# A change to a kernel

A Trainium2 kernel in Tile for eight cores. Each change is traced through the code before it is run; then its result is given, and at the end why.

## The inputs

From the reference program:

~~~python
D_MODEL = 2048
BATCH = 1
SEQ = 256
DEPTH = 2
CONV_DIM = D_MODEL // 2
CONV_GROUPS = 8
CONV_GROUP_DIM = CONV_DIM // CONV_GROUPS
CONV_WIDTH = 31
CONV_PAD = (CONV_WIDTH - 1) // 2
SGU_DIM = D_MODEL // 2
SGU_HEADS = 8
SGU_HEAD_DIM = SGU_DIM // SGU_HEADS
CHUNK = 128
IN_DIM = 2 * CONV_DIM + 2 * SGU_DIM
MIX_DIM = CONV_DIM + SGU_DIM
FNET_GROUPS = 8
FNET_GROUP_DIM = D_MODEL // FNET_GROUPS
D_FF = ((8 * D_MODEL + 3 * 256 - 1) // (3 * 256)) * 256
N_EVEN = (DEPTH + 1) // 2
N_ODD = DEPTH // 2
RMS_EPS = 1e-6
LN_EPS = 1e-5
kernel_name = "hybrid_conv_sgu_fnet_encoder"
_first_inputs = setup_float32
_narrow_inputs = setup_float32
~~~

The reference program's inputs, by name, type and shape, before any split over the cores:

~~~text
x: bfloat16 [1, 256, 2048]
mix_norm_g: bfloat16 [2, 2048]
ffn_norm_g: bfloat16 [2, 2048]
final_norm_g: bfloat16 [2048]
ab_w_in: bfloat16 [1, 2048, 4096]
conv_dw_w: bfloat16 [1, 31, 1024]
conv_dw_b: bfloat16 [1, 1024]
conv_ln_g: bfloat16 [1, 1024]
conv_ln_b: bfloat16 [1, 1024]
sgu_ln_g: bfloat16 [1, 1024]
sgu_ln_b: bfloat16 [1, 1024]
sgu_w: bfloat16 [1, 8, 128, 128]
sgu_b: bfloat16 [1, 8, 128]
ab_w_out: bfloat16 [1, 2048, 2048]
fnet_w_out: bfloat16 [1, 2048, 2048]
fnet_b_out: bfloat16 [1, 2048]
ffn_w_gate: bfloat16 [2, 2048, 5632]
ffn_w_up: bfloat16 [2, 2048, 5632]
ffn_w_down: bfloat16 [2, 5632, 2048]
~~~

## The kernel

This version passes the check below. Lines that stand in the diff are not repeated here, as marked.

~~~python
import ml_dtypes
import numpy as np
import concourse.bass as bass
from concourse import mybir
AF = mybir.ActivationFunctionType
OP = mybir.AluOpType
AX = mybir.AxisListType
BF = mybir.dt.bfloat16
F32 = mybir.dt.float32
PSUM = bass.MemoryType.PSUM
G8 = [list(range(8))]
RMS_EPS = 1e-6
LN_EPS = 1e-5
D = 2048
FS = 704
def input_shard_spec():
    m = ("core_a", "core_b", "hbm")
    return {
        "conv_dw_w": (None, None, m),
        "conv_dw_b": (None, m),
        "conv_ln_g": (None, m),
        "conv_ln_b": (None, m),
        "sgu_ln_g": (None, m),
        "sgu_ln_b": (None, m),
        "sgu_w": (None, m, None, None),
        "sgu_b": (None, m, None),
        "ab_w_out": (None, None, m),
        "fnet_w_out": (None, None, m),
        "fnet_b_out": (None, m),
        "ffn_w_gate": (None, None, m),
        "ffn_w_up": (None, None, m),
        "ffn_w_down": (None, m, None),
    }
def _tables():
    ident = np.eye(128)
    center = 0.5 * (np.eye(128) - 1.0 / 128)
    n = np.arange(256)
    ang = 2 * np.pi * np.outer(n, n) / 256
    c, s = np.cos(ang) / 16, np.sin(ang) / 16
    dft = np.concatenate([c, s, -s], axis=1).reshape(2, 128, 768).transpose(1, 0, 2)
    return (
        np.concatenate([ident, center], axis=1).astype(ml_dtypes.bfloat16),
        np.ascontiguousarray(dft).astype(ml_dtypes.bfloat16),
    )
def kernel(tc, ins, outs):
    nc = tc.nc
    ins = {k: v[tuple(slice(None) for _ in v.shape)] for k, v in ins.items()}
    PE, ACT, DVE, POOL, SP = nc.tensor, nc.scalar, nc.vector, nc.gpsimd, nc.sync
    out = outs[0][0]
    x = ins["x"][0]
    t_id, t_dft = _tables()
    d_id = nc.inline_tensor(t_id, "tab_id")
    d_dft = nc.inline_tensor(t_dft, "tab_dft")
    pid = SP.partition_id()
    import contextlib
    with contextlib.ExitStack() as es:
        def pool(name, **kw):
            return es.enter_context(tc.tile_pool(name=name, bufs=1, **kw))
        cst = pool("cst")
        wts = pool("wts")
        act = pool("act")
        rcv = pool("rcv")
        tmp = es.enter_context(tc.tile_pool(name="tmp", bufs=2))
        pm = es.enter_context(tc.tile_pool(name="pm", bufs=6, space=PSUM))
        pq = es.enter_context(tc.tile_pool(name="pq", bufs=2, space=PSUM))
        def mmps(name="mm"):
# ... lines 67 to 142 stand in the diff
            ("x1a", [128, 8, 256], BF), ("x1b", [128, 8, 256], BF), ("f0a", [128, 8, 1], F32), ("f0b", [128, 8, 1], F32),
            ("p0a", [128, 8, 256], BF), ("p0b", [128, 8, 256], BF), ("m1", [128, 8, 2], F32),
            ("f1a", [128, 8, 1], F32), ("f1b", [128, 8, 1], F32),
            ("oa", [128, 8, 258], BF), ("ob", [128, 8, 258], BF),
        ):
            R[name] = rcv.tile(shape, dt, name="r_" + name)
        extra = {"fya": "yc", "fyb": "ys", "x3a": "x1a", "x3b": "x1b", "p1a": "p0a", "p1b": "p0b"}
        cc = es.enter_context(tc.collective(
            replica_groups=G8, shared_outs=[t[:] for t in R.values()], sems=len(R) + len(extra)))
        sem = dict(zip([*R, *extra], cc.sems))
        for k, v in extra.items():
            R[k] = R[v]
        def xchg(name, src, kind="repeat"):
            pat = "R p f -> S p R f" if kind == "repeat" else "R p S f -> S p R f"
            inc = cc.remote_dma_broadcast_einops(R[name][:], src, remote_sem=sem[name], **{kind: pat})
            cc.wait_inc(sem[name], inc, acquire=[R[name][:]])
# ... lines 159 to 234 stand in the diff
                PE.matmul(ps[:, 0:256], lhsT=wi[g][:, k, :], rhs=xT[:, k, :], start=(k == 0), stop=(k == 15))
# ... lines 236 to 244 stand in the diff
                PE.matmul(pv[:, h * 128:(h + 1) * 128], lhsT=xT[:, k, h * 128:(h + 1) * 128], rhs=wi[3][:, k, :],
                          start=(k == 0), stop=(k == 15))
# ... lines 247 to 284 stand in the diff
        sm = act.tile([128, 2], F32, name="sm2")
        DVE.tensor_tensor(out=sm[:], in0=ss[:, 0:2], in1=ss[:, 0:2], op=OP.mult)
        sv = act.tile([128, 2], F32, name="sv")
# ... lines 288 to 320 stand in the diff
            DVE.tensor_scalar(s[:], s[:], 1.0 / D, RMS_EPS, OP.mult, OP.add)
            rsqrt(o, s[:])
        def r_bcast(name):
            r = tmp.tile([128, 1], F32, name="rr")
            stat_r(r[:], name, 1)
            dg = tmp.tile([128, 128], F32, name="dgf")
            DVE.tensor_scalar(dg[:], ident, r[:], None, OP.mult)
            ps = smps()
            PE.matmul(ps[:, 0:128], lhsT=ones[:], rhs=dg[:], start=True, stop=True)
# ... lines 330 to 383 stand in the diff
                        ms = [q * 2 + j, 8 + q * 2 + j]
                        for b, m in zip(banks, ms):
                            for k in range(5):
                                PE.matmul(b[:, j * 128:(j + 1) * 128], lhsT=wdm[k][:, m * 128:(m + 1) * 128],
                                          rhs=hT[:, h, k, :], start=(k == 0), stop=False)
                        for i, b in enumerate(banks):
# ... lines 390 to 435 stand in the diff
                n = 0
                for t in range(2):
                    for part in range(2):
                        PE.matmul(ps[:, m * 128:(m + 1) * 128],
                                  lhsT=uv[:, t, part * 256 + m * 128:part * 256 + (m + 1) * 128],
                                  rhs=dft[:, t, part * 512 + h * 128:part * 512 + (h + 1) * 128],
# ... lines 442 to 481 stand in the diff
            s = tmp.tile([128, 1], F32, name="fs")
            DVE.tensor_reduce(s[:], ro[:, :, 256:258], axis=AX.XY, op=OP.add)
            DVE.tensor_scalar(s[:], s[:], 1.0 / D, RMS_EPS, OP.mult, OP.add)
            rf = tmp.tile([128, 1], F32, name="rf")
            rsqrt(rf[:], s[:])
            ot = tmp.tile([128, 8, 256], BF, name="ot", tag="big")
            DVE.tensor_scalar(ot[:, 0:5, :], ro[:, 0:5, 0:256], rf[:], None, OP.mult)
            ACT.activation(ot[:, 5:8, :], ro[:, 5:8, 0:256], AF.Copy, scale=rf[:])
            SP.dma_start(out=out[h * 128:(h + 1) * 128, :], in_=ot[:].rearrange("p r f -> p (r f)"))
~~~

## The check

Each version is built for the chip and then run in the instruction-level simulator with its race detector on. The run must end, and the outputs must be finite and agree with the reference within bounds. A version can fail by a data race, a semaphore race, a deadlock, NaN or inf, wrong values, a read of memory that it has not written, or a refusal by the build. The simulator fills memory that was never written with NaN and refuses most reads of bytes that still belong to an earlier tile. Tile gives a tile its slot at its first write; tiles of one tag take their slots in the order in which the code first writes them, while other ready work may be reordered; a deadlock over slots is found when the kernel is built.

## Change 1, to the kernel above

~~~diff
--- before.py
+++ after.py
@@ -67,76 +67,82 @@
             return pm.tile([128, 512], F32, name=name, tag="mm")
         def smps(name="sm"):
             return pq.tile([128, 512], F32, name=name, tag="sm")
+        es.enter_context(tc.manual_schedule())
+        dep_info = mybir.DependencyInfo(mybir.DependencyClass.Sync, mybir.DependencyReason.DATA)
+        gate = [None]
+        def load(o, i):
+            d = SP.dma_start(out=o, in_=i)
+            if gate[0] is not None:
+                tc.add_manual_dep(d.ins, gate[0].ins.name, dep_info, reason="exchange first")
+            return d
         xh = [act.tile([128, D], BF, name=f"xh{h}", tag=f"pm{h}") for h in range(2)]
         idt = cst.tile([128, 256], BF, name="idt")
-        rows = cst.tile([64, 128], BF, name="rows")
+        rowa = cst.tile([47, 128], BF, name="rowa")
+        rowb = cst.tile([13, 128], BF, name="rowb")
+        row1 = cst.tile([1, 768], BF, name="row1")
+        sw = cst.tile([128, 128], BF, name="sw")
+        ACT.dma_start(out=rowa[0:16], in_=ins["mix_norm_g"][0].rearrange("(n p) -> n p", p=128))
+        ACT.dma_start(out=rowa[16:47], in_=ins["conv_dw_w"][0])
+        SP.dma_start(out=idt[:], in_=d_id[:])
         for h in range(2):
             SP.dma_start(out=xh[h][:], in_=x[h * 128:(h + 1) * 128, :])
-        ACT.dma_start(out=idt[:], in_=d_id[:])
         ident, center = idt[:, 0:128], idt[:, 128:256]
-        pa = ACT.partition_id()
-        r16 = lambda ap: ap.rearrange("(n p) -> n p", p=128)
-        ACT.dma_start(out=rows[0:16], in_=r16(ins["mix_norm_g"][0]))
-        ACT.dma_start(out=rows[31:62], in_=ins["conv_dw_w"][0])
         wi = [wts.tile([128, 16, 128], BF, name=f"wi{g}", tag=f"wi{g}") for g in range(4)]
         wsrc = ins["ab_w_in"][0].rearrange("(n p) f -> p n f", p=128)
-        for g in (1, 0, 3, 2):
+        def load_wi(g):
             for hh in range(2):
-                SP.dma_start(
-                    out=wi[g][:, hh * 8:hh * 8 + 8, :],
-                    in_=wsrc[:, hh * 8:hh * 8 + 8, bass.ds(pid * 128 + 1024 * g, 128)])
-        ACT.dma_start(out=rows[16:18], in_=ins["mix_norm_g"][1:2, bass.ds(pa * 256, 256)].rearrange("a (n p) -> (a n) p", p=128))
-        ACT.dma_start(out=rows[18:20], in_=ins["ffn_norm_g"][0:1, bass.ds(pa * 256, 256)].rearrange("a (n p) -> (a n) p", p=128))
-        ACT.dma_start(out=rows[20:22], in_=ins["ffn_norm_g"][1:2, bass.ds(pa * 256, 256)].rearrange("a (n p) -> (a n) p", p=128))
-        ACT.dma_start(out=rows[22:24], in_=ins["fnet_b_out"][0].rearrange("(n p) -> n p", p=128))
-        ACT.dma_start(out=rows[24:26], in_=ins["final_norm_g"][0:256].rearrange("(n p) -> n p", p=128))
-        ACT.dma_start(out=rows[26:27], in_=ins["conv_dw_b"])
-        ACT.dma_start(out=rows[27:28], in_=ins["conv_ln_g"])
-        ACT.dma_start(out=rows[28:29], in_=ins["conv_ln_b"])
-        ACT.dma_start(out=rows[29:30], in_=ins["sgu_ln_g"])
-        ACT.dma_start(out=rows[30:31], in_=ins["sgu_ln_b"])
-        sw = cst.tile([128, 128], BF, name="sw")
-        ACT.dma_start(out=sw[:], in_=ins["sgu_w"][0, 0])
-        row1 = cst.tile([1, 512], BF, name="row1")
-        ACT.dma_start(out=row1[:, 0:128], in_=ins["sgu_b"][0])
-        ACT.dma_start(out=row1[:, 128:256], in_=ins["sgu_ln_b"])
+                load(wi[g][:, hh * 8:hh * 8 + 8, :],
+                     wsrc[:, hh * 8:hh * 8 + 8, bass.ds(pid * 128 + 1024 * g, 128)])
+        own = lambda ap: ap[:, bass.ds(pid * 256, 256)].rearrange("a (n p) -> (a n) p", p=128)
+        load_wi(1)
+        load(sw[:], ins["sgu_w"][0, 0])
+        load(row1[:, 0:128], ins["sgu_b"][0])
+        load(row1[:, 128:256], ins["sgu_ln_b"])
+        load_wi(0)
+        load(rowb[6:7], ins["conv_dw_b"])
+        load(rowb[7:8], ins["conv_ln_g"])
+        load(rowb[8:9], ins["conv_ln_b"])
+        load(rowb[9:10], ins["sgu_ln_g"])
+        load_wi(3)
+        load(rowb[0:2], own(ins["mix_norm_g"][1:2]))
+        load(rowb[2:4], own(ins["ffn_norm_g"][0:1]))
+        load(rowb[4:6], own(ins["ffn_norm_g"][1:2]))
+        load_wi(2)
         fg = ins["final_norm_g"].rearrange("(a d) -> a d", a=1)
-        ACT.dma_start(out=row1[:, 256:512], in_=fg[:, bass.ds(pa * 256, 256)])
+        load(row1[:, 256:512], fg[:, bass.ds(pid * 256, 256)])
+        load(row1[:, 512:768], ins["fnet_b_out"])
+        load(rowb[10:13], ins["conv_dw_w"][0, 0:3])
         xo = act.tile([128, 2, 256], BF, name="xo")
-        ACT.dma_start(out=xo[:], in_=x.rearrange("(h p) f -> p h f", p=128)[:, :, bass.ds(pa * 256, 256)])
+        load(xo[:], x.rearrange("(h p) f -> p h f", p=128)[:, :, bass.ds(pid * 256, 256)])
+        def load_sq(w, key):
+            for hh in range(2):
+                load(w[:, hh * 8:hh * 8 + 8, :],
+                     ins[key][0].rearrange("(n p) f -> p n f", p=128)[:, hh * 8:hh * 8 + 8, :])
         wo = wts.tile([128, 16, 256], BF, name="wo")
-        for hh in range(2):
-            SP.dma_start(out=wo[:, hh * 8:hh * 8 + 8, :],
-                         in_=ins["ab_w_out"][0].rearrange("(n p) f -> p n f", p=128)[:, hh * 8:hh * 8 + 8, :])
-        def load_gu(l):
-            w = wts.tile([128, 16, 2 * FS], BF, name=f"gu{l}", tag="gu")
-            srcs = [ins[k][l].rearrange("(n p) f -> p n f", p=128) for k in ("ffn_w_gate", "ffn_w_up")]
-            for j, s in enumerate(srcs):
-                for lo, hi in ((0, 256), (256, 640)):
-                    for hh in range(2):
-                        SP.dma_start(out=w[:, hh * 8:hh * 8 + 8, j * 640 + lo:j * 640 + hi], in_=s[:, hh * 8:hh * 8 + 8, lo:hi])
-            for j, s in enumerate(srcs):
-                SP.dma_start(out=w[:, :, 1280 + 64 * j:1344 + 64 * j], in_=s[:, :, 640:704])
-            return w
-        def load_d(l):
-            w = [wts.tile([128, D], BF, name=f"wd{l}_{k}", tag=f"wi{k}" if l == 1 and k < 4 else f"wd{l}_{k}") for k in range(5)]
-            wt = wts.tile([128, D // 2], BF, name=f"wdt{l}")
+        load_sq(wo, "ab_w_out")
+        gus, wds = {}, {}
+        for l in range(2):
+            gus[l] = (wts.tile([128, 16, 2, 256], BF, name=f"gua{l}", tag="gua"),
+                      wts.tile([128, 16, 2, 448], BF, name=f"gub{l}", tag="gub"))
+            wds[l] = ([wts.tile([128, D], BF, name=f"wd{l}_{k}", tag=f"wi{k}" if l == 1 and k < 4 else f"wd{l}_{k}") for k in range(5)],
+                      wts.tile([128, D // 2], BF, name=f"wdt{l}"))
+        def load_gu(l, lo, hi, js=(0, 1), hhs=(0, 1)):
+            for j in js:
+                s = ins[("ffn_w_gate", "ffn_w_up")[j]][l].rearrange("(n p) f -> p n f", p=128)
+                for hh in hhs:
+                    k = slice(hh * 8, hh * 8 + 8)
+                    o = gus[l][0][:, k, j, lo:hi] if hi <= 256 else gus[l][1][:, k, j, lo - 256:hi - 256]
+                    load(o, s[:, k, lo:hi])
+        def load_d(l, ks, tail=True):
             s = ins["ffn_w_down"][l]
-            for k in range(5):
-                SP.dma_start(out=w[k][:], in_=s[k * 128:(k + 1) * 128, :])
-            SP.dma_start(out=wt[0:64, :], in_=s[640:704, 0:1024])
-            SP.dma_start(out=wt[64:128, :], in_=s[640:704, 1024:2048])
-            return w, wt
-        gu0 = load_gu(0)
-        wd0 = load_d(0)
+            for k in ks:
+                load(wds[l][0][k][:], s[k * 128:(k + 1) * 128, :])
+            if tail:
+                load(wds[l][1][0:64, :], s[640:704, 0:1024])
+                load(wds[l][1][64:128, :], s[640:704, 1024:2048])
+        load_gu(0, 0, 256, js=(0,))
         dft = cst.tile([128, 2, 768], BF, name="dft")
-        SP.dma_start(out=dft[:], in_=d_dft[:])
         wf = wts.tile([128, 16, 256], BF, name="wf")
-        for hh in range(2):
-            SP.dma_start(out=wf[:, hh * 8:hh * 8 + 8, :],
-                         in_=ins["fnet_w_out"][0].rearrange("(n p) f -> p n f", p=128)[:, hh * 8:hh * 8 + 8, :])
-        wd1 = load_d(1)
-        gu1 = load_gu(1)
         R = {}
         for name, shape, dt in (
             ("yc", [128, 8, 256], BF), ("ys", [128, 8, 256], BF), ("sst", [128, 8, 4], F32),
@@ -159,76 +165,60 @@
         ones = cst.tile([128, 128], F32, name="ones")
         onesb = cst.tile([128, 128], BF, name="onesb")
         nhalf = cst.tile([128, 4], F32, name="nhalf")
-        POOL.memset(ones[:], 1.0)
-        POOL.memset(onesb[:], 1.0)
-        POOL.memset(nhalf[:], -0.5)
         ypad = act.tile([128, 286], BF, name="ypad")
-        POOL.memset(ypad[:], 0.0)
+        DVE.memset(ones[:], 1.0)
+        DVE.memset(onesb[:], 1.0)
+        DVE.memset(nhalf[:], -0.5)
+        DVE.memset(ypad[:], 0.0)
         dum = cst.tile([1, 8], F32, name="dum")
-        ACT.activation(dum[:], nhalf[0:1, 0:4].broadcast_to([1, 8]) if False else ones[0:1, 0:8], AF.Gelu)
+        ACT.activation(dum[:], ones[0:1, 0:8], AF.Gelu)
+        def rsqrt(o, v):
+            POOL.tensor_tensor(out=o, in0=v, in1=nhalf[:, 0:v.shape[-1]], op=OP.pow)
         psc = smps()
-        PE.matmul(psc[:, 0:62], lhsT=rows[0:62, :], rhs=ident[0:62, 0:62], start=True, stop=True)
-        col = cst.tile([128, 62], F32, name="col")
-        DVE.tensor_copy(col[:], psc[:, 0:62])
-        def rsqrt(o, v):
-            n = v.shape[-1]
-            POOL.tensor_tensor(out=o, in0=v, in1=nhalf[:, 0:n], op=OP.pow)
+        PE.matmul(psc[:, 0:47], lhsT=rowa[:], rhs=ident[0:47, 0:47], start=True, stop=True)
+        cola = cst.tile([128, 47], F32, name="cola")
+        colt = cst.tile([128, 31], BF, name="colt")
+        DVE.tensor_copy(cola[:], psc[:, 0:47])
+        DVE.tensor_copy(colt[:], psc[:, 16:47])
+        cm = act.tile([128, 31, 128], BF, name="cm")
+        def build_cm(lo, hi):
+            n = hi - lo
+            DVE.tensor_tensor(out=cm[:, lo:hi, :], in0=center.unsqueeze(1).broadcast_to([128, n, 128]),
+                              in1=colt[:, lo:hi].unsqueeze(2).broadcast_to([128, n, 128]), op=OP.mult)
+        build_cm(0, 8)
         xT = act.tile([128, 16, 256], BF, name="xT")
         st0 = act.tile([128, 2], F32, name="st0")
         rs0 = act.tile([128, 2], F32, name="rs0")
         v0 = act.tile([128, 2], F32, name="v0")
+        psT = {}
         for h in range(2):
             jk = tmp.tile([128, D], BF, name="jk", tag="big")
-            if h == 0:
-                ACT.activation(jk[:], xh[h][:], AF.Square, accum_out=st0[:, h:h + 1])
-            else:
-                DVE.scalar_tensor_tensor(jk[:], xh[h][:], 1.0, xh[h][:], OP.mult, OP.mult, accum_out=st0[:, h:h + 1])
-            DVE.tensor_scalar(v0[:, h:h + 1], st0[:, h:h + 1], 1.0 / D, RMS_EPS, OP.mult, OP.add)
-            rsqrt(rs0[:, h:h + 1], v0[:, h:h + 1])
-            dg = tmp.tile([128, 128], BF, name="dg")
-            DVE.tensor_scalar(dg[:], ident, rs0[:, h:h + 1], None, OP.mult)
+            ACT.activation(jk[:], xh[h][:], AF.Square, accum_out=st0[:, h:h + 1])
+        for h in range(2):
             for b in range(4):
-                ps = mmps()
+                ps = psT[h, b] = mmps()
                 for j in range(4):
                     PE.matmul(ps[:, j * 128:(j + 1) * 128], lhsT=xh[h][:, (b * 4 + j) * 128:(b * 4 + j + 1) * 128],
-                              rhs=dg[:], start=True, stop=True)
-                if b % 2 == 0:
+                              rhs=ident, start=True, stop=True)
+                if (h, b) in ((1, 2), (1, 3)):
+                    for j in range(4):
+                        ACT.activation(xT[:, b * 4 + j, h * 128:(h + 1) * 128], ps[:, j * 128:(j + 1) * 128],
+                                       AF.Copy, scale=cola[:, b * 4 + j:b * 4 + j + 1])
+                else:
                     DVE.tensor_tensor(
                         out=xT[:, b * 4:b * 4 + 4, h * 128:(h + 1) * 128],
                         in0=ps[:].rearrange("p (a b) -> p a b", a=4),
-                        in1=col[:, b * 4:b * 4 + 4].unsqueeze(2).broadcast_to([128, 4, 128]), op=OP.mult)
-                else:
-                    for j in range(4):
-                        ACT.activation(xT[:, b * 4 + j, h * 128:(h + 1) * 128], ps[:, j * 128:(j + 1) * 128],
-                                       AF.Copy, scale=col[:, b * 4 + j:b * 4 + j + 1])
-        cm = act.tile([128, 31, 128], BF, name="cm")
-        for k in range(31):
-            (POOL if k % 3 else DVE).tensor_scalar(cm[:, k, :], center, col[:, 31 + k:32 + k], None, OP.mult)
-        psb = smps()
-        bcol = cst.tile([128, 1], BF, name="bcol")
-        DVE.tensor_scalar(bcol[:], col[:, 26:27], 2.0, None, OP.mult)
-        PE.matmul(psb[0:1, 0:128], lhsT=bcol[:], rhs=center, start=True, stop=True)
-        brow = cst.tile([1, 128], BF, name="brow")
-        DVE.tensor_copy(brow[:], psb[0:1, 0:128])
-        pst = smps()
-        PE.matmul(pst[:, 0:128], lhsT=sw[:], rhs=ident, start=True, stop=True)
-        swT = cst.tile([128, 128], BF, name="swT")
-        DVE.tensor_copy(swT[:], pst[:, 0:128])
-        pss = smps()
-        PE.matmul(pss[0:1, 0:128], lhsT=onesb[:, 0:1], rhs=swT[:], start=True, stop=True)
-        srow = cst.tile([1, 128], F32, name="srow")
-        DVE.tensor_copy(srow[:], pss[0:1, 0:128])
-        lbrow = cst.tile([1, 128], F32, name="lbrow")
-        DVE.tensor_copy(lbrow[:], row1[:, 128:256])
-        psB = smps()
-        PE.matmul(psB[:, 0:128], lhsT=onesb[0:1, :], rhs=row1[:, 0:128], start=True, stop=False)
-        PE.matmul(psB[:, 0:128], lhsT=lbrow[:], rhs=srow[:], start=False, stop=True)
-        sbias = cst.tile([128, 128], F32, name="sbias")
-        DVE.tensor_copy(sbias[:], psB[:, 0:128])
-        psg = smps()
-        PE.matmul(psg[:, 0:256], lhsT=onesb[0:1, :], rhs=row1[:, 256:512], start=True, stop=True)
-        gfin = cst.tile([128, 256], F32, name="gfin")
-        DVE.tensor_copy(gfin[:], psg[:, 0:256])
+                        in1=cola[:, b * 4:b * 4 + 4].unsqueeze(2).broadcast_to([128, 4, 128]), op=OP.mult)
+        DVE.tensor_scalar(v0[:], st0[:], 1.0 / D, RMS_EPS, OP.mult, OP.add)
+        rsqrt(rs0[:], v0[:])
+        rb0 = act.tile([128, 256], F32, name="rb0")
+        psr = smps()
+        for h in range(2):
+            dg = tmp.tile([128, 128], F32, name="dgf")
+            DVE.tensor_scalar(dg[:], ident, rs0[:, h:h + 1], None, OP.mult)
+            PE.matmul(psr[:, h * 128:(h + 1) * 128], lhsT=ones[:], rhs=dg[:], start=True, stop=True)
+        DVE.tensor_copy(rb0[:], psr[:, 0:256])
+        build_cm(8, 20)
         def zT(g):
             ps = mmps()
             for k in range(16):
@@ -236,9 +226,16 @@
             return ps
         pg = zT(1)
         th = act.tile([128, 256], F32, name="th")
-        ACT.activation(th[:], pg[:, 0:256], AF.Tanh, scale=0.5)
+        DVE.tensor_tensor(out=th[:], in0=pg[:, 0:256], in1=rb0[:], op=OP.mult)
+        ACT.activation(th[:], th[:], AF.Tanh, scale=0.5)
+        DVE.scalar_tensor_tensor(th[:], th[:], 1.0, rb0[:], OP.add, OP.mult)
+        build_cm(20, 31)
+        pst = smps()
+        PE.matmul(pst[:, 0:128], lhsT=sw[:], rhs=ident, start=True, stop=True)
+        swT = cst.tile([128, 128], BF, name="swT")
+        DVE.tensor_copy(swT[:], pst[:, 0:128])
         pa_ = zT(0)
-        DVE.scalar_tensor_tensor(ypad[:, 15:271], th[:], 1.0, pa_[:, 0:256], OP.add, OP.mult)
+        DVE.tensor_tensor(out=ypad[:, 15:271], in0=pa_[:, 0:256], in1=th[:], op=OP.mult)
         pv = mmps()
         for h in range(2):
             for k in range(16):
@@ -247,38 +244,54 @@
         vg = act.tile([128, 256], F32, name="vg")
         sst = act.tile([128, 4], F32, name="sst")
         for h in range(2):
-            ACT.activation(vg[:, h * 128:(h + 1) * 128], pv[:, h * 128:(h + 1) * 128], AF.Gelu, accum_out=sst[:, h:h + 1])
+            hs = slice(h * 128, (h + 1) * 128)
+            ACT.activation(vg[:, hs], pv[:, hs], AF.Gelu, scale=rs0[:, h:h + 1], accum_out=sst[:, h:h + 1])
             jk = tmp.tile([128, 128], F32, name="jk2")
-            DVE.scalar_tensor_tensor(jk[:], vg[:, h * 128:(h + 1) * 128], 1.0, vg[:, h * 128:(h + 1) * 128],
-                                     OP.mult, OP.mult, accum_out=sst[:, 2 + h:3 + h])
+            DVE.scalar_tensor_tensor(jk[:], vg[:, hs], 1.0, vg[:, hs], OP.mult, OP.mult, accum_out=sst[:, 2 + h:3 + h])
         xchg("sst", sst[:])
-        pc = mmps()
-        for h in range(2):
-            for k in range(31):
-                PE.matmul(pc[:, h * 128:(h + 1) * 128], lhsT=ypad[:, h * 128 + k:h * 128 + k + 128], rhs=cm[:, k, :],
-                          start=(k == 0), stop=False)
-            PE.matmul(pc[:, h * 128:(h + 1) * 128], lhsT=onesb[0:1, :], rhs=brow[:], start=False, stop=True)
+        psc2 = smps()
+        PE.matmul(psc2[:, 0:13], lhsT=rowb[:], rhs=ident[0:13, 0:13], start=True, stop=True)
+        colb = cst.tile([128, 13], F32, name="colb")
+        DVE.tensor_copy(colb[:], psc2[:, 0:13])
+        gh = cst.tile([128, 2], F32, name="gh")
+        DVE.tensor_scalar(gh[:], colb[:, 7:9], 0.5, None, OP.mult)
+        bcol = cst.tile([128, 1], BF, name="bcol")
+        DVE.tensor_scalar(bcol[:], colb[:, 6:7], 2.0, None, OP.mult)
+        psb = smps()
+        PE.matmul(psb[0:1, 0:128], lhsT=bcol[:], rhs=center, start=True, stop=True)
+        PE.matmul(psb[0:1, 128:256], lhsT=onesb[:, 0:1], rhs=swT[:], start=True, stop=True)
+        brow = cst.tile([1, 128], BF, name="brow")
+        DVE.tensor_copy(brow[:], psb[0:1, 0:128])
+        srow = cst.tile([1, 128], F32, name="srow")
+        DVE.tensor_copy(srow[:], psb[0:1, 128:256])
+        lbrow = cst.tile([1, 128], F32, name="lbrow")
+        DVE.tensor_copy(lbrow[:], row1[:, 128:256])
+        pc = [mmps(), mmps()]
         xc = act.tile([128, 256], BF, name="xc")
-        cst_ = act.tile([128, 2], F32, name="cst_")
+        cs = act.tile([128, 2], F32, name="cs")
         crs = act.tile([128, 2], F32, name="crs")
         cv = act.tile([128, 2], F32, name="cv")
-        DVE.tensor_copy(xc[:], pc[:, 0:256])
-        for h in range(2):
+        cdgs = []
+        for h in range(2):
+            hs = slice(h * 128, (h + 1) * 128)
+            for k in range(31):
+                PE.matmul(pc[h][:, 0:128], lhsT=ypad[:, h * 128 + k:h * 128 + k + 128], rhs=cm[:, k, :],
+                          start=(k == 0), stop=False)
+            PE.matmul(pc[h][:, 0:128], lhsT=onesb[0:1, :], rhs=brow[:], start=False, stop=True)
             jk = tmp.tile([128, 128], BF, name="jk3")
-            ACT.activation(jk[:], pc[:, h * 128:(h + 1) * 128], AF.Square, accum_out=cst_[:, h:h + 1])
-        DVE.tensor_scalar(cv[:], cst_[:], 1.0 / 128, LN_EPS, OP.mult, OP.add)
-        rsqrt(crs[:], cv[:])
-        pt = mmps()
-        for h in range(2):
+            ACT.activation(jk[:], pc[h][:, 0:128], AF.Square, accum_out=cs[:, h:h + 1])
+            DVE.tensor_copy(xc[:, hs], pc[h][:, 0:128])
+            DVE.tensor_scalar(cv[:, h:h + 1], cs[:, h:h + 1], 1.0 / 128, LN_EPS, OP.mult, OP.add)
+            rsqrt(crs[:, h:h + 1], cv[:, h:h + 1])
             dg = tmp.tile([128, 128], BF, name="dg")
-            DVE.tensor_scalar(dg[:], ident, crs[:, h:h + 1], None, OP.mult)
-            PE.matmul(pt[:, h * 128:(h + 1) * 128], lhsT=xc[:, h * 128:(h + 1) * 128], rhs=dg[:], start=True, stop=True)
-        pu = zT(2)
-        uT = act.tile([128, 256], BF, name="uT")
-        ACT.activation(uT[:], pu[:, 0:256], AF.Gelu)
-        yc = act.tile([128, 256], BF, name="yc")
-        ACT.activation(yc[:], pt[:, 0:256], AF.Silu, scale=col[:, 27:28], bias=col[:, 28:29])
-        xchg("yc", yc[:])
+            cdgs.append(dg)
+            if h == 0:
+                DVE.tensor_scalar(dg[:], ident, crs[:, h:h + 1], None, OP.mult)
+        psB = smps()
+        PE.matmul(psB[:, 0:128], lhsT=onesb[0:1, :], rhs=row1[:, 0:128], start=True, stop=False)
+        PE.matmul(psB[:, 0:128], lhsT=lbrow[:], rhs=srow[:], start=False, stop=True)
+        sbias = cst.tile([128, 128], F32, name="sbias")
+        ACT.copy(out=sbias[:], in_=psB[:, 0:128])
         ss = act.tile([128, 4], F32, name="ss")
         DVE.tensor_reduce(ss[:], R["sst"][:].rearrange("p r f -> p f r"), axis=AX.X, op=OP.add)
         DVE.tensor_scalar(ss[:], ss[:], 1.0 / 1024, None, OP.mult)
@@ -288,33 +301,60 @@
         DVE.scalar_tensor_tensor(sv[:], ss[:, 2:4], LN_EPS, sm[:], OP.add, OP.subtract)
         srs = act.tile([128, 2], F32, name="srs")
         rsqrt(srs[:], sv[:])
+        DVE.tensor_scalar(cdgs[1][:], ident, crs[:, 1:2], None, OP.mult)
+        pt = mmps()
+        PE.matmul(pt[:, 0:128], lhsT=xc[:, 0:128], rhs=cdgs[0][:], start=True, stop=True)
+        pu = zT(2)
+        PE.matmul(pt[:, 128:256], lhsT=xc[:, 128:256], rhs=cdgs[1][:], start=True, stop=True)
+        yc = act.tile([128, 256], BF, name="yc")
+        qh = act.tile([128, 256], F32, name="qh")
+        tq = act.tile([128, 256], F32, name="tq")
+        ACT.activation(tq[:], pt[:, 0:256], AF.Tanh, scale=gh[:, 0:1], bias=gh[:, 1:2])
+        DVE.tensor_scalar(qh[:], pt[:, 0:256], gh[:, 0:1], gh[:, 1:2], OP.mult, OP.add)
+        DVE.scalar_tensor_tensor(yc[:], tq[:], 1.0, qh[:], OP.add, OP.mult)
+        xchg("yc", yc[:])
         vn = act.tile([128, 256], BF, name="vn")
         pmx = mmps()
+        us = act.tile([128, 256], F32, name="us")
+        uT = act.tile([128, 256], BF, name="uT")
+        DVE.tensor_tensor(out=us[:], in0=pu[:, 0:256], in1=rb0[:], op=OP.mult)
+        ACT.activation(uT[:], us[:], AF.Gelu)
         for h in range(2):
             DVE.tensor_scalar(vn[:, h * 128:(h + 1) * 128], vg[:, h * 128:(h + 1) * 128],
                               ss[:, h:h + 1], srs[:, h:h + 1], OP.subtract, OP.mult)
             PE.matmul(pmx[:, h * 128:(h + 1) * 128], lhsT=vn[:, h * 128:(h + 1) * 128], rhs=swT[:], start=True, stop=True)
         mx = act.tile([128, 256], F32, name="mx")
         DVE.scalar_tensor_tensor(mx[:].rearrange("p (h q) -> p h q", h=2), pmx[:, 0:256].rearrange("p (h q) -> p h q", h=2),
-                                 col[:, 29:30], sbias[:].unsqueeze(1).broadcast_to([128, 2, 128]), OP.mult, OP.add)
+                                 colb[:, 9:10], sbias[:].unsqueeze(1).broadcast_to([128, 2, 128]), OP.mult, OP.add)
         ys = act.tile([128, 256], BF, name="ys")
-        DVE.tensor_tensor(out=ys[:], in0=mx[:], in1=uT[:], op=OP.mult)
+        gate[0] = DVE.tensor_tensor(out=ys[:], in0=mx[:], in1=uT[:], op=OP.mult)
         xchg("ys", ys[:])
-        xf = [act.tile([128, 2, 2, 128], F32, name=f"xf{l}") for l in range(3)]
+        load_gu(0, 0, 256, js=(1,))
+        ACT.activation(dum[:], ones[0:1, 0:8], AF.Silu)
         HN = ("a", "b")
-        def send_normed(l, h, gcol, xres, stat_name, xname):
+        hi = act.tile([128, 2, 2, 128], BF, name="hi")
+        lo = act.tile([128, 2, 2, 128], BF, name="lo")
+        hi2 = act.tile([128, 2, 2, 128], BF, name="hi2", tag="xc2")
+        lo2 = act.tile([128, 2, 2, 128], BF, name="lo2", tag="vn2")
+        v3 = lambda ap: ap.rearrange("p (m t) -> p m t", m=2)
+        def send_normed(h, gcol, ps, xname):
             msg = tmp.tile([128, 2, 128], BF, name="msg")
-            for m in range(2):
-                ACT.activation(msg[:, m, :], xres[:, m, h, :], AF.Copy, scale=col[:, gcol + m:gcol + m + 1])
+            last = DVE.tensor_tensor(out=msg[:], in0=v3(ps[:, 0:256]),
+                                     in1=colb[:, gcol:gcol + 2].unsqueeze(2).broadcast_to([128, 2, 128]), op=OP.mult)
             xchg(xname, msg[:].rearrange("p m t -> p (m t)"))
             sq = tmp.tile([128, 2, 128], BF, name="sq")
-            DVE.tensor_tensor(out=sq[:], in0=xres[:, :, h, :], in1=xres[:, :, h, :], op=OP.mult)
+            ACT.activation(sq[:], v3(ps[:, 0:256]), AF.Square)
+            return sq, last
+        def send_stat(h, sq, stat_name):
             ps = smps()
             for m in range(2):
                 PE.matmul(ps[:, 0:1], lhsT=sq[:, m, :], rhs=onesb[:, 0:1], start=(m == 0), stop=(m == 1))
             sc = tmp.tile([128, 1], F32, name="sc")
             DVE.tensor_copy(sc[:], ps[:, 0:1])
             xchg(stat_name, sc[:])
+        def split(h, hi, lo, ps):
+            ACT.copy(out=hi[:, h], in_=v3(ps[:, 0:256]))
+            DVE.tensor_tensor(out=lo[:, h], in0=v3(ps[:, 0:256]), in1=hi[:, h], op=OP.subtract)
         def stat_r(o, name, n):
             s = tmp.tile([128, n], F32, name="str")
             DVE.tensor_reduce(s[:], R[name][:].rearrange("p r f -> p f r"), axis=AX.X, op=OP.add)
@@ -330,54 +370,71 @@
             rb = tmp.tile([128, 128], F32, name="rb")
             DVE.tensor_copy(rb[:], ps[:, 0:128])
             return rb
-        for h in range(2):
-            ps = mmps()
-            for m in range(2):
+        px, sqs = [], []
+        for h in range(2):
+            ps = mmps()
+            px.append(ps)
+            for m in range(2):
+                ms = slice(m * 128, (m + 1) * 128)
+                PE.matmul(ps[:, ms], lhsT=xo[:, h, ms], rhs=ident, start=True, stop=False)
                 for k in range(16):
                     src = R["yc"][:, k, h * 128:(h + 1) * 128] if k < 8 else R["ys"][:, k - 8, h * 128:(h + 1) * 128]
-                    PE.matmul(ps[:, m * 128:(m + 1) * 128], lhsT=wo[:, k, m * 128:(m + 1) * 128], rhs=src,
-                              start=(k == 0), stop=False)
-                PE.matmul(ps[:, m * 128:(m + 1) * 128], lhsT=xo[:, h, m * 128:(m + 1) * 128], rhs=ident, start=False, stop=True)
-            DVE.tensor_copy(xf[0][:, :, h, :], ps[:, 0:256].rearrange("p (m t) -> p m t", m=2))
-            send_normed(0, h, 18, xf[0], "f0" + HN[h], "x1" + HN[h])
-        def ffn(l, xr, fr, pr, gu, wd):
-            wdm, wdt = wd
+                    PE.matmul(ps[:, ms], lhsT=wo[:, k, ms], rhs=src, start=False, stop=(k == 15))
+            sq, gate[0] = send_normed(h, 2, ps, "x1" + HN[h])
+            sqs.append(sq)
+        for h in range(2):
+            send_stat(h, sqs[h], "f0" + HN[h])
+            split(h, hi, lo, px[h])
+        load_gu(0, 256, 512)
+        load_gu(0, 512, 704)
+        load_d(0, range(5))
+        load(dft[:], d_dft[:])
+        load_sq(wf, "fnet_w_out")
+        load_d(1, (0, 1), tail=False)
+        def ffn(l, xr, fr, pr):
+            ga, gb = gus[l]
+            wdm, wdt = wds[l]
             hT = act.tile([128, 2, 6, 128], BF, name=f"hT{l}", tag="cm")
-            for h in range(2):
-                rb = None
-                xg = R[xr + HN[h]]
-                for fb in range(6):
-                    ps = mmps()
-                    if fb < 5:
-                        for j in range(2):
+            rbs = {}
+            pend = []
+            def evac(fb, h, ps):
+                if h not in rbs:
+                    rbs[h] = r_bcast(fr + HN[h])
+                rb = rbs[h]
+                if fb < 5:
+                    gs = tmp.tile([128, 2, 128], F32, name="gs")
+                    DVE.tensor_tensor(out=gs[:], in0=v3(ps[:, 0:256]),
+                                      in1=rb[:].unsqueeze(1).broadcast_to([128, 2, 128]), op=OP.mult)
+                    sg = tmp.tile([128, 128], F32, name="sg")
+                    ACT.activation(sg[:], gs[:, 0, :], AF.Silu)
+                    DVE.tensor_tensor(out=hT[:, h, fb, :], in0=sg[:], in1=gs[:, 1, :], op=OP.mult)
+                else:
+                    gs = tmp.tile([128, 128], F32, name="gst")
+                    DVE.tensor_tensor(out=gs[:], in0=ps[:, 0:128], in1=rb[:], op=OP.mult)
+                    sg = tmp.tile([128, 128], F32, name="sgt")
+                    ACT.activation(sg[64:128, :], gs[0:64, :], AF.Silu)
+                    DVE.tensor_tensor(out=hT[64:128, h, 5, :], in0=sg[64:128, :], in1=gs[64:128, :], op=OP.mult)
+                    ACT.copy(out=hT[0:64, h, 5, :], in_=hT[64:128, h, 5, :])
+            for fbs in ((0, 1), (2, 3), (4, 5)):
+                for h in range(2):
+                    xg = R[xr + HN[h]]
+                    for fb in fbs:
+                        ps = mmps()
+                        for j in range(2 if fb < 5 else 1):
                             for k in range(16):
-                                PE.matmul(ps[:, j * 128:(j + 1) * 128],
-                                          lhsT=gu[:, k, j * 640 + fb * 128:j * 640 + fb * 128 + 128],
+                                if fb < 2:
+                                    w = ga[:, k, j, fb * 128:fb * 128 + 128]
+                                elif fb < 5:
+                                    w = gb[:, k, j, fb * 128 - 256:fb * 128 - 128]
+                                else:
+                                    w = gb[:, k, :, 384:448]
+                                PE.matmul(ps[:, j * 128:(j + 1) * 128], lhsT=w,
                                           rhs=xg[:, k // 2, (k % 2) * 128:(k % 2) * 128 + 128],
                                           start=(k == 0), stop=(k == 15))
-                    else:
-                        for k in range(16):
-                            PE.matmul(ps[:, 0:128], lhsT=gu[:, k, 1280:1408],
-                                      rhs=xg[:, k // 2, (k % 2) * 128:(k % 2) * 128 + 128],
-                                      start=(k == 0), stop=(k == 15))
-                    if rb is None:
-                        rb = r_bcast(fr + HN[h])
-                    if fb < 5:
-                        gs = tmp.tile([128, 2, 128], F32, name="gs")
-                        DVE.tensor_tensor(out=gs[:], in0=ps[:, 0:256].rearrange("p (j t) -> p j t", j=2),
-                                          in1=rb[:].unsqueeze(1).broadcast_to([128, 2, 128]), op=OP.mult)
-                        sg = tmp.tile([128, 128], F32, name="sg")
-                        ACT.activation(sg[:], gs[:, 0, :], AF.Silu)
-                        DVE.tensor_tensor(out=hT[:, h, fb, :], in0=sg[:], in1=gs[:, 1, :], op=OP.mult)
-                    else:
-                        gs = tmp.tile([128, 128], F32, name="gst")
-                        DVE.tensor_tensor(out=gs[:], in0=ps[:, 0:128], in1=rb[:], op=OP.mult)
-                        sg = tmp.tile([128, 128], F32, name="sgt")
-                        ACT.activation(sg[64:128, :], gs[0:64, :], AF.Silu)
-                        DVE.tensor_tensor(out=hT[64:128, h, 5, :], in0=sg[64:128, :], in1=gs[64:128, :], op=OP.mult)
-                        ACT.copy(out=hT[0:64, h, 5, :], in_=hT[64:128, h, 5, :])
+                        evac(fb, h, ps)
+            lasts = []
             for h in range(2):
-                msg = act.tile([128, 16, 128], BF, name=f"pm{h}", tag=f"pm{h}")
+                msg = act.tile([128, 16, 128], BF, name=f"pm{l}{h}", tag=f"pm{h}")
                 for q in range(4):
                     banks = [mmps(), mmps()]
                     for j in range(2):
@@ -390,46 +447,47 @@
                             c = (q * 2 + j) * 128
                             PE.matmul(b[:, j * 128:(j + 1) * 128], lhsT=wdt[i * 64:(i + 1) * 64, c:c + 128],
                                       rhs=hT[i * 64:(i + 1) * 64, h, 5, :], start=False, stop=True)
-                    for i, b in enumerate(banks):
-                        m = i * 8 + q * 2
-                        dst = msg[:, m:m + 2, :]
-                        srcv = b[:, 0:256].rearrange("p (m t) -> p m t", m=2)
-                        if i == 0:
-                            ACT.copy(out=dst, in_=srcv)
-                        else:
-                            DVE.tensor_copy(dst, srcv)
+                    m = q * 2
+                    ACT.copy(out=msg[:, m:m + 2, :], in_=v3(banks[0][:, 0:256]))
+                    last = DVE.tensor_copy(msg[:, 8 + m:10 + m, :], v3(banks[1][:, 0:256]))
                 xchg(pr + HN[h], msg[:].rearrange("p (s m) t -> p s (m t)", s=8), kind="rearrange")
-        ffn(0, "x1", "f0", "p0", gu0, wd0)
+            return last
+        gate[0] = ffn(0, "x1", "f0", "p0")
+        load_gu(1, 0, 256, js=(0,))
         cdg = cst.tile([128, 2, 512], BF, name="cdg")
         for m in range(2):
-            POOL.tensor_scalar(cdg[:, m, :], dft[:, m, 0:512], col[:, 16 + m:17 + m], None, OP.mult)
-        x2b = act.tile([128, 2, 2, 128], BF, name="x2b", tag="th")
+            DVE.tensor_scalar(cdg[:, m, :], dft[:, m, 0:512], colb[:, m:m + 1], None, OP.mult)
         st1 = act.tile([128, 2], F32, name="st1")
-        for h in range(2):
-            ps = mmps()
+        px, sqs = [], []
+        for h in range(2):
+            ps = mmps()
+            px.append(ps)
+            for t in (hi, lo):
+                PE.matmul(ps[:, 0:256], lhsT=ident, rhs=t[:, h].rearrange("p m t -> p (m t)"), start=(t is hi), stop=False)
             for r in range(8):
-                PE.matmul(ps[:, 0:256], lhsT=ident, rhs=R["p0" + HN[h]][:, r, :], start=(r == 0), stop=(r == 7))
-            DVE.tensor_tensor(out=xf[1][:, :, h, :], in0=ps[:, 0:256].rearrange("p (m t) -> p m t", m=2),
-                              in1=xf[0][:, :, h, :], op=OP.add)
+                PE.matmul(ps[:, 0:256], lhsT=ident, rhs=R["p0" + HN[h]][:, r, :], start=False, stop=(r == 7))
             sq = tmp.tile([128, 2, 128], BF, name="sq")
-            DVE.tensor_tensor(out=sq[:], in0=xf[1][:, :, h, :], in1=xf[1][:, :, h, :], op=OP.mult)
-            ACT.copy(out=x2b[:, :, h, :], in_=xf[1][:, :, h, :])
+            ACT.activation(sq[:], v3(ps[:, 0:256]), AF.Square)
+            DVE.tensor_copy(hi2[:, h], v3(ps[:, 0:256]))
             pz = smps()
             for m in range(2):
                 PE.matmul(pz[:, 0:1], lhsT=sq[:, m, :], rhs=onesb[:, 0:1], start=(m == 0), stop=(m == 1))
-            DVE.tensor_copy(st1[:, h:h + 1], pz[:, 0:1])
+            gate[0] = DVE.tensor_copy(st1[:, h:h + 1], pz[:, 0:1])
         xchg("m1", st1[:])
+        load_gu(1, 0, 256, js=(1,))
         uv = act.tile([128, 2, 512], BF, name="uv", tag="xT")
         puv = []
         for h in range(2):
             ps = mmps()
             for m in range(2):
-                PE.matmul(ps[:], lhsT=x2b[:, m, h, :], rhs=cdg[:, m, :], start=(m == 0), stop=(m == 1))
+                PE.matmul(ps[:], lhsT=hi2[:, h, m, :], rhs=cdg[:, m, :], start=(m == 0), stop=(m == 1))
             puv.append(ps)
+            DVE.tensor_tensor(out=lo2[:, h], in0=v3(px[h][:, 0:256]), in1=hi2[:, h], op=OP.subtract)
         r1 = act.tile([128, 2], F32, name="r1")
         stat_r(r1[:], "m1", 2)
         DVE.tensor_scalar(uv[:, 0, :], puv[0][:], r1[:, 0:1], None, OP.mult)
         ACT.activation(uv[:, 1, :], puv[1][:], AF.Copy, scale=r1[:, 1:2])
+        px = []
         for h in range(2):
             ps = mmps()
             for m in range(2):
@@ -442,40 +500,55 @@
                                   start=(n == 0), stop=(n == 3))
                         n += 1
             fm = tmp.tile([128, 256], BF, name="fm")
-            DVE.tensor_copy(fm[:], ps[:, 0:256])
+            gate[0] = DVE.tensor_copy(fm[:], ps[:, 0:256])
             xchg("fy" + HN[h], fm[:])
-        for h in range(2):
-            ps = mmps()
+        load_gu(1, 256, 704, js=(0,), hhs=(0,))
+        for h in range(2):
+            ps = mmps()
+            px.append(ps)
+            for m in range(2):
+                ms = slice(m * 128, (m + 1) * 128)
+                PE.matmul(ps[:, ms], lhsT=row1[:, 512 + m * 128:640 + m * 128], rhs=onesb[0:1, :], start=True, stop=False)
+                for t in (hi2, lo2):
+                    PE.matmul(ps[:, ms], lhsT=ident, rhs=t[:, h, m, :], start=False, stop=False)
+        sqs = []
+        for h in range(2):
+            ps = px[h]
             fr = R["fy" + HN[h]]
             for m in range(2):
+                ms = slice(m * 128, (m + 1) * 128)
                 for k in range(16):
-                    PE.matmul(ps[:, m * 128:(m + 1) * 128], lhsT=wf[:, k, m * 128:(m + 1) * 128],
-                              rhs=fr[:, k // 2, (k % 2) * 128:(k % 2) * 128 + 128], start=(k == 0), stop=(k == 15))
-                DVE.scalar_tensor_tensor(xf[2][:, m, h, :], ps[:, m * 128:(m + 1) * 128], col[:, 22 + m:23 + m],
-                                         xf[1][:, m, h, :], OP.add, OP.add)
-            send_normed(1, h, 20, xf[2], "f1" + HN[h], "x3" + HN[h])
-        xhi = act.tile([128, 2, 2, 128], BF, name="xhi", tag="vg")
-        xlo = act.tile([128, 2, 2, 128], BF, name="xlo", tag="mx")
-        for h in range(2):
-            POOL.tensor_copy(xhi[:, :, h, :], xf[2][:, :, h, :])
-            POOL.tensor_tensor(out=xlo[:, :, h, :], in0=xf[2][:, :, h, :], in1=xhi[:, :, h, :], op=OP.subtract)
-        ffn(1, "x3", "f1", "p1", gu1, wd1)
+                    PE.matmul(ps[:, ms], lhsT=wf[:, k, ms],
+                              rhs=fr[:, k // 2, (k % 2) * 128:(k % 2) * 128 + 128], start=False, stop=(k == 15))
+            sq, gate[0] = send_normed(h, 4, ps, "x3" + HN[h])
+            sqs.append(sq)
+        for h in range(2):
+            send_stat(h, sqs[h], "f1" + HN[h])
+            split(h, hi, lo, px[h])
+        load_gu(1, 256, 704, js=(0,), hhs=(1,))
+        load_gu(1, 256, 704, js=(1,))
+        load_d(1, (2, 3, 4))
+        psg = smps()
+        PE.matmul(psg[:, 0:256], lhsT=onesb[0:1, :], rhs=row1[:, 256:512], start=True, stop=True)
+        gfin = cst.tile([128, 256], F32, name="gfin")
+        DVE.tensor_copy(gfin[:], psg[:, 0:256])
+        ffn(1, "x3", "f1", "p1")
         for h in range(2):
             ps = mmps()
             pr = R["p1" + HN[h]]
             for m in range(2):
-                PE.matmul(ps[:, m * 128:(m + 1) * 128], lhsT=xhi[:, m, h, :], rhs=ident, start=True, stop=False)
-                PE.matmul(ps[:, m * 128:(m + 1) * 128], lhsT=xlo[:, m, h, :], rhs=ident, start=False, stop=False)
+                ms = slice(m * 128, (m + 1) * 128)
+                for t in (hi, lo):
+                    PE.matmul(ps[:, ms], lhsT=t[:, h, m, :], rhs=ident, start=(t is hi), stop=False)
                 for r in range(8):
-                    PE.matmul(ps[:, m * 128:(m + 1) * 128], lhsT=pr[:, r, m * 128:(m + 1) * 128], rhs=ident,
-                              start=False, stop=(r == 7))
+                    PE.matmul(ps[:, ms], lhsT=pr[:, r, ms], rhs=ident, start=False, stop=(r == 7))
             om = tmp.tile([128, 258], BF, name="om")
             jk = tmp.tile([128, 256], BF, name="jk4")
             sc = tmp.tile([128, 1], F32, name="sc")
             ACT.activation(jk[:], ps[:, 0:256], AF.Square, accum_out=sc[:])
+            DVE.tensor_tensor(out=om[:, 0:256], in0=ps[:, 0:256], in1=gfin[:], op=OP.mult)
             DVE.tensor_copy(om[:, 256:257], sc[:])
             DVE.tensor_tensor(out=om[:, 257:258], in0=sc[:], in1=om[:, 256:257], op=OP.subtract)
-            DVE.tensor_tensor(out=om[:, 0:256], in0=ps[:, 0:256], in1=gfin[:], op=OP.mult)
             xchg("o" + HN[h], om[:])
         for h in range(2):
             ro = R["o" + HN[h]]
~~~

### Trace

1. The diff, hunk by hunk.
 - Hunk 1: adds `tc.manual_schedule()`, gated `load`, `rowa`/`rowb` and a wider `row1` in place of `rows`, `gua`/`gub` in place of `gu`, and `wds`. Nearly all loads move to SP.
 - Hunk 2: memsets move to DVE. `rsqrt` moves up, `cola`/`colt` replace `col`, `cm` is built in three parts, `xT` is left un-normalised, `rb0` comes from `psr`.
 - Hunk 3: `th`, `swT` and `ypad` use `rb0`.
 - Hunk 4: `colb`, `gh`, `brow`, `srow`, two `pc` banks, `cdgs`, `sbias`.
 - Hunk 5: SiLU through tanh, `us`, gate on `ys`, `hi`/`lo`/`hi2`/`lo2`, `send_normed`, `send_stat`, `split`.
 - Hunk 6: residual added in PSUM before `yc`/`ys`; ffn loop in pairs of `fb`.
 - Hunk 7: evacuation of the down projection, `cdg`, residual sums in PSUM, `lo2`.
 - Hunk 8: fnet bias and residual enter PSUM first, then `wf`; `psg`, last sum, `om`.

2. Do the gates form a cycle? `load` adds a dependency on `gate[0]`, always an instruction already written. The first gate is the `ys` multiply. It needs wi0..3, `sw`, `row1[:, 0:256]` and `rowb`, all loaded on SP with `gate[0]` still `None`. The second gate is the `msg` multiply for h=1. It needs `wo` and `xo`, also ungated. ffn 0 needs `gua0` j=0 (ungated), j=1 (after `ys`), then the rest after `msg`. The third is ffn 0's `last`, which needs gu0 and wd0, placed earlier on SP. The fourth and fifth (`st1`, `fm`) need `dft`, loaded after `msg`; the last, `msg` of the second `send_normed`, needs `wf`, also loaded then. No load ahead on SP needs a result that needs a later load. Closed for the printed lines; which engine issues the exchange lies in left-out or builder code.

3. Slots of shared tags. `wd1_0` and `wd1_1` take tags `wi0` and `wi1`, first written after `msg`, past all `zT` readers. `wd1_2` and `wd1_3` come later still. `gua1` is first written after ffn 0, whose last `ga` read is `fb=1`. `gub1` is written after `fm`. `pm00` takes `xh0`'s slot after the transposes. Each earlier tile's last reader precedes the new first write.

4. PSUM slots, six for `mm`. Each of the eight `psT` tiles is evacuated immediately after its four matmuls, so the seventh waits only for the first evacuation, which needs `cola`, made earlier. Mid-kernel: `pg`, `pa_`, `pv`, `pc[0]`, `pc[1]`, `pt`, then `pu` reuses `pg`'s slot, read by `th` long before, and `pmx` reuses `pa_`'s. Around the DFT: `px` 2, `puv` 2, then two more for the DFT outputs, making 6; the fnet `px` pair takes slots whose readers (`lo2`, `uv`) are already written. `pq` with two slots has every tile copied out in order. No cycle.

5. Column indices. `colb` from `rowb`: 0:2 mix_norm layer 1, 2:4 and 4:6 ffn norms, 6 conv bias, 7 and 8 conv LN, 9 sgu gain. Rows 10:13 are filled by `conv_dw_w[0, 0:3]`, so no unwritten row reaches the matmul. Uses: `gcol` 2 and 4, `colb[:, 6:7]`, `7:9`, `9:10`, and `m` for `cdg`. All agree. `row1[:, 512:768]` is loaded from `fnet_b_out`, 256 wide.

6. Arithmetic of the moved norm. `psr[p, h*128+t]` = sum over rows of ones times diagonal = `rs0[t, h]`, so `rb0` broadcasts the token factor. `th = (tanh + 1) * rb0`, then `ypad = pa_ * th`, the normalised product, the factor 2 offset by `center`'s 0.5. `pv` is token-major, so `scale=rs0[:, h:h+1]` is the right axis. `yc = (tanh(z/2)+1) * z/2` is SiLU. These hold.

7. Weight slices. `fb=2` reads `gb` 0:128, `fb=4` reads 256:384, `fb=5` reads `gb[:, k, :, 384:448]`, two runs of 64, gate then up, as the old 1280:1408 held. The loads write 0:256 and 256:448 of `gub`, so all bytes exist. The partition dimension is dim 0, as the Trainium skill's SBUF page requires.

8. Several accumulation groups in one bank: is each closed before the next start? The Trainium skill's PSUM page states that a start matmul clears the written-bits of the whole 2 KiB bank over its quadrants, not the data, and that a later matmul without start overwrites where the bit is clear.
 - `psr`, `psb`, `pt`, `pmx`: one-matmul groups, closed.
 - mix output: for m=0, `xo` start, then 16 `k`, stop; then m=1. Closed.
 - ffn gate/up: j=0 finishes its 16 before j=1. Closed.
 - ffn down: each j runs k=0..4 and the tail before the next j, per bank. Closed.
 - `px` after ffn 0: one group over 0:256. Closed.
 - last sum: m=0 runs hi, lo, 8 `r`; then m=1. Closed.

9. The fnet sum differs. The first loop runs, for each h:
 `PE.matmul(ps[:, ms], lhsT=row1[...], rhs=onesb[0:1, :], start=True, stop=False)` and then `hi2`, `lo2` with `start=False`, for m=0 and then m=1. The `wf` matmuls come in a second loop, all with `start=False`.
 By hand, h=0, one bank `ps`:
 - m=0: start clears the bank's bits; columns 0:128 get the bias, bits set; `hi2` and `lo2` add. Columns 0:128 hold bias + residual.
 - m=1: the bias matmul on columns 128:256 has `start=True`. M is 128, so all four quadrants are written, and the bits of the entire bank clear, columns 0:128 included. Its own bits set again; `hi2`, `lo2` add.
 - second loop, m=0, k=0: `start=False` on columns 0:128, bits clear, so the product overwrites bias and residual and sets the bits. k=1..15 add.
 - m=1, k=0..15: bits set, all add; columns 128:256 are right.
 Does anything set the bits of columns 0:128 in between? Between the m=1 start and that k=0, every matmul on this bank writes columns 128:256; the h=1 work is on another live tile, hence another bank. Nothing does. PE order is fixed, so this holds on every schedule, for h=0 and h=1.

10. What follows from step 9. In each core the first 128 of its 256 features lose `fnet_b_out` and the whole residual stream of the preceding layers. `send_normed` sends that as `x3`, `send_stat` sums its squares, and `split` carries it as `hi`/`lo` into the last sum. Values stay finite, since k=0 overwrites with real products, and no unwritten byte is read. Half the features are wrong by the residual itself, far beyond rounding, and the final norm spreads the wrong scale to the rest.

11. Remaining places. `hi`/`lo` are rewritten by the second `split`, after the PE reads following ffn 0. `x3` reuses `x1`'s receive buffer: a core sends it only after `fy` from all cores, and each sends `fy` after its ffn 0 reads on the PE. `om` is filled fully before `xchg`. GpSimd's remaining `pow` works on SBUF operands only. Nothing fails here.

12. Weighing. Slots, gates and operands give no refusal or cycle in the printed lines. The lost partial sum in the fnet bank is certain on every schedule, so the forecast is a run that ends with finite outputs differing from the reference. The remaining doubt is whether the run meets something in unseen lines first.

Verdict before the run: it gives wrong values (chance of passing: 10 in 100).

### Result

The version was refused by the build.

~~~text
AssertionError: matmul: the stationary operand (lhsT) lowers to [[14336, 128], [448, 2], [1, 64]], which must be a [K, M] pattern with exactly one free dimension (got 3 dims including the partition dim); slice or rearrange lhsT so its free dims merge (the compiler back end: "RHS AP can only have one free dimension")
~~~

## Trying a fix

The message names an `lhsT` of `[[14336, 128], [448, 2], [1, 64]]`. 14336 = 16 * 2 * 448 is one partition of `gub`; 448 is its step over `j`. That is `w = gb[:, k, :, 384:448]` at `fb` 5: two runs of 64 that cannot merge. Step 7 found the right bytes but not the shape limit. The change's split of `gu` into `[128, 16, 2, 448]` set it off; the old `1280:1408` was one run. One repair puts both tails adjacent: each row becomes gate 384, up 384, tails 64 + 64, still 896 columns, so the message order of gate then up stays. No other printed `lhsT` has two free dims. Step 9's lost sum is mended too, by one 256-wide start. Tile sizes sum to about 210 KiB, so `hi`, `lo`, `hi2`, `lo2` take dead tiles' tags.

~~~diff
--- before.py
+++ after.py
@@ -124,5 +124,5 @@
         for l in range(2):
             gus[l] = (wts.tile([128, 16, 2, 256], BF, name=f"gua{l}", tag="gua"),
-                      wts.tile([128, 16, 2, 448], BF, name=f"gub{l}", tag="gub"))
+                      wts.tile([128, 16, 896], BF, name=f"gub{l}", tag="gub"))
             wds[l] = ([wts.tile([128, D], BF, name=f"wd{l}_{k}", tag=f"wi{k}" if l == 1 and k < 4 else f"wd{l}_{k}") for k in range(5)],
                       wts.tile([128, D // 2], BF, name=f"wdt{l}"))
@@ -132,6 +132,10 @@
                 for hh in hhs:
                     k = slice(hh * 8, hh * 8 + 8)
-                    o = gus[l][0][:, k, j, lo:hi] if hi <= 256 else gus[l][1][:, k, j, lo - 256:hi - 256]
-                    load(o, s[:, k, lo:hi])
+                    if hi <= 256:
+                        load(gus[l][0][:, k, j, lo:hi], s[:, k, lo:hi])
+                    else:
+                        for a, b, base in ((lo, min(hi, 640), j * 384 - 256), (640, hi, 128 + j * 64)):
+                            if a < b:
+                                load(gus[l][1][:, k, base + a:base + b], s[:, k, a:b])
         def load_d(l, ks, tail=True):
             s = ins["ffn_w_down"][l]
@@ -333,8 +337,8 @@
         ACT.activation(dum[:], ones[0:1, 0:8], AF.Silu)
         HN = ("a", "b")
-        hi = act.tile([128, 2, 2, 128], BF, name="hi")
-        lo = act.tile([128, 2, 2, 128], BF, name="lo")
-        hi2 = act.tile([128, 2, 2, 128], BF, name="hi2", tag="xc2")
-        lo2 = act.tile([128, 2, 2, 128], BF, name="lo2", tag="vn2")
+        hi = act.tile([128, 2, 2, 128], BF, name="hi", tag="vg")
+        lo = act.tile([128, 2, 2, 128], BF, name="lo", tag="mx")
+        hi2 = act.tile([128, 2, 2, 128], BF, name="hi2", tag="th")
+        lo2 = act.tile([128, 2, 2, 128], BF, name="lo2", tag="rb0")
         v3 = lambda ap: ap.rearrange("p (m t) -> p m t", m=2)
         def send_normed(h, gcol, ps, xname):
@@ -426,7 +430,7 @@
                                     w = ga[:, k, j, fb * 128:fb * 128 + 128]
                                 elif fb < 5:
-                                    w = gb[:, k, j, fb * 128 - 256:fb * 128 - 128]
+                                    w = gb[:, k, j * 384 + fb * 128 - 256:j * 384 + fb * 128 - 128]
                                 else:
-                                    w = gb[:, k, :, 384:448]
+                                    w = gb[:, k, 768:896]
                                 PE.matmul(ps[:, j * 128:(j + 1) * 128], lhsT=w,
                                           rhs=xg[:, k // 2, (k % 2) * 128:(k % 2) * 128 + 128],
@@ -507,9 +511,9 @@
             ps = mmps()
             px.append(ps)
+            for t in (hi2, lo2):
+                PE.matmul(ps[:, 0:256], lhsT=ident, rhs=t[:, h].rearrange("p m t -> p (m t)"), start=(t is hi2), stop=False)
             for m in range(2):
                 ms = slice(m * 128, (m + 1) * 128)
-                PE.matmul(ps[:, ms], lhsT=row1[:, 512 + m * 128:640 + m * 128], rhs=onesb[0:1, :], start=True, stop=False)
-                for t in (hi2, lo2):
-                    PE.matmul(ps[:, ms], lhsT=ident, rhs=t[:, h, m, :], start=False, stop=False)
+                PE.matmul(ps[:, ms], lhsT=row1[:, 512 + m * 128:640 + m * 128], rhs=onesb[0:1, :], start=False, stop=False)
         sqs = []
         for h in range(2):
~~~

Every `gub` operand is now one contiguous run of 128, and the loads fill 0:384, 384:768 and 768:896. The fnet bank has a single start over both halves, so later matmuls only add. The four shared tags free 4096 bytes per partition, and `vg`, `mx`, `th` and `rb0` have had their last reads before the new first writes. Remaining risk: the space total, the manual dependencies, or an ordering fault across cores that the refused build hid. Chance of passing: 70 in 100.

The patched version stopped with an error in the simulator.

~~~text
concourse.bass_interp.WorkerFailure: Worker process crashed during simulation: 2 (exit code 1), 3 (exit code 1), 4 (exit code 1), 5 (exit code 1), 6 (exit code 1), 7 (exit code 1), 8 (exit code 1)
Worker 2 raised RuntimeError: I-1462: start=False matmul into mm_1436 outside an open accumulation group in that PSUM bank (none started, already stopped, or the data belongs to another group): missing start=True?
(The other workers' errors are in this exception's `raised`, and on stderr.)
~~~

### A second try, on top of the first

The build now passes, so the first cause was right; the patch fell short on the bank of step 9. Its one group opens 256 wide at `hi2`, but the second loop keeps `stop=(k == 15)` for each `m`. So m=0, k=15 ends the bank's group, and m=1, k=0 with `start=False` finds it already stopped. If tiles and instructions share one count, the numbers fit: after `mm_1436` come 4 matmuls, the second tile and its 4, then 16 for m=0; the next is 1436 + 26 = 1462. The other multi-half sums with a stop per half also have a start per half, and the sum after ffn 0 is 256 wide throughout. The repair is one stop, at m=1, k=15; a new start there would clear the residual's bits.

~~~diff
--- before.py
+++ after.py
@@ -524,5 +524,5 @@
                 for k in range(16):
                     PE.matmul(ps[:, ms], lhsT=wf[:, k, ms],
-                              rhs=fr[:, k // 2, (k % 2) * 128:(k % 2) * 128 + 128], start=False, stop=(k == 15))
+                              rhs=fr[:, k // 2, (k % 2) * 128:(k % 2) * 128 + 128], start=False, stop=(m == 1 and k == 15))
             sq, gate[0] = send_normed(h, 4, ps, "x3" + HN[h])
             sqs.append(sq)
~~~

The bank's group now runs from the wide `hi2` matmul to the last `wf` matmul of m=1, so all `start=False` writes fall inside it, and `send_normed`, `split` read after the only stop. The h=1 group lies in another bank. The run had already passed ffn 0 on the failing core. What remains unproved is the second half: the rewrite of `hi` and `lo`, the reused receive buffers, and the final values. Chance of passing: 82 in 100.

The patched version passed the check.

The run bears out the two patches together for the check; the patched version was not run on a chip. They cure the fault: `gub` keeps its 896 columns, and fnet has one group per bank. Given up: a load that crosses column 640 becomes two, and the residual tiles wait for their tags' old readers. No run tested whether the "about 210 KiB" made the shared tags necessary, or ran step 9's fault alone. The printed lines show no other place to mend.

## Why change 1 failed

The deciding rule comes from the build's message: a stationary operand has exactly one free dimension. The old `gu` layout kept to it by loading gate and up tails side by side. The second message adds the simulator's rule as these matmuls met it: here a `start=False` matmul needed an open group in its bank. The Trainium skill's PSUM page gives the stop flag no observable effect on hardware, so only the simulator enforced this one. The second try moves nothing but that flag: by itself it quiets the simulator's check and changes nothing that a chip would do.

On a chip. The build refuses this version, so no program exists and nothing reaches a chip.

The trace in hindsight. Step 7 went wrong. It wrote out the deciding pattern, "two runs of 64, gate then up", and closed it on three points only: that the order matches the old `1280:1408`, that the loads had written those bytes and that the partition is dim 0. It took for granted that a stationary operand may have two free dimensions. The doubt should at least have stayed open. Step 12's "operands give no refusal" inherits this. Step 1 also errs, without effect on the verdict, in saying that `swT` uses `rb0`: `swT` is a plain copy of `pst`, the product of `sw` and `ident`.

Step 9's second fault is well argued from the PSUM page. The refusal hides it, so it was never run. The patched version does not have it: `start=(t is hi2)` on `ps[:, 0:256]` is the bank's only start while that sum is built, and the bias matmuls use `start=False`. The second message was not that fault: it came after the first try had merged the two groups but left a stop for each half.

To carry over. When a repacked weight tile changes how a matmul's lhsT is sliced, write the slice out as step and count pairs and check that its free dimensions merge into one. Showing that the bytes were loaded does not make the operand legal. When two accumulation groups of a bank are merged, move the stop as well as the start, since the simulator checks that the group is still open.
